# A change to a kernel

A Trainium2 kernel in raw Bass. Each change is traced through the code before it is run; then its result is given, and at the end why.

## The inputs

From the reference program:

~~~python
D_MODEL = 1024
BATCH = 1
SEQ = 128
DEPTH = 2
DEC_BATCH = 1
DEC_SEQ = 256
PAST_LEN = 128
GRID_W = 64
N_EVEN = (DEPTH + 1) // 2
N_ODD = DEPTH // 2
EPS = 1e-6
GN_EPS = 64e-5
ROPE_BASE = 10000.0
Q_BLOCK = 128
H_A = 4
DK_A = 64
DV_A = 128
ALPHA_RANK = 16
GATE_NORM = 16.0
CHUNK = 64
H_B = 8
N_B = 64
W_LORA = 64
A_LORA = 64
G_LORA = 128
H_C = 8
Q_RANK = 256
KV_RANK = 128
NOPE_C = 64
ROPE_C = 32
DV_C = 64
H_D = 4
DH_D = 64
DV_D = 128
N_EXPERTS = 16
N_GROUPS = 4
EXPERTS_PER_GROUP = N_EXPERTS // N_GROUPS
TOP_K = 2
D_FF_EXPERT = 512
MIX_WIDTH = H_A * DV_A + H_B * N_B
EVEN_SPLITS = (H_A * DK_A, H_A * DK_A, H_A * DV_A, H_A * DV_A, 2 * ALPHA_RANK,
               H_B * N_B, H_B * N_B, H_B * N_B, 2 * W_LORA, 2 * A_LORA, G_LORA)
ODD_SPLITS = (Q_RANK, KV_RANK, ROPE_C, H_D * 2 * DH_D, H_D * 2 * DH_D, H_D * DV_D)
EVEN_COLS = sum(EVEN_SPLITS)
ODD_COLS = sum(ODD_SPLITS)
kernel_name = 'hybrid_diffusion_prefix_trunk_step'
~~~

The reference program's inputs, by name, type and shape:

~~~text
x_prompt: float32 [1, 128, 1024]
x_sample: float32 [1, 256, 1024]
state_gla: float32 [1, 1, 2, 4, 64, 128]
state_rwkv: float32 [1, 1, 2, 8, 64, 64]
cache_mla_ckv: float32 [1, 1, 128, 128]
cache_mla_krope: float32 [1, 1, 128, 32]
cache_diff_k: float32 [1, 1, 4, 2, 128, 64]
cache_diff_v: float32 [1, 1, 4, 128, 128]
c: float32 [1, 1024]
c_ctx: float32 [1024]
norm_g: float32 [2, 2, 1024]
w_mod: float32 [2, 1024, 6144]
b_mod: float32 [2, 6144]
ev_w_in: float32 [1, 1024, 3488]
gla_a_up: float32 [1, 2, 16, 256]
gla_a_b: float32 [1, 2, 256]
gla_o_g: float32 [1, 128]
rw_w0: float32 [1, 2, 512]
rw_w2: float32 [1, 2, 64, 512]
rw_a0: float32 [1, 2, 512]
rw_a2: float32 [1, 2, 64, 512]
rw_g2: float32 [1, 128, 512]
rw_kk: float32 [1, 512]
rw_ka: float32 [1, 512]
rw_rk: float32 [1, 8, 64]
rw_gn_g: float32 [1, 512]
rw_gn_b: float32 [1, 512]
ev_w_out: float32 [1, 1024, 1024]
od_w_in: float32 [1, 1024, 1952]
mla_qa_g: float32 [1, 256]
mla_q_up: float32 [1, 256, 768]
mla_kva_g: float32 [1, 128]
mla_kv_up: float32 [1, 128, 1024]
mla_qn_g: float32 [1, 96]
mla_kn_g: float32 [1, 96]
diff_qn_g: float32 [1, 64]
diff_kn_g: float32 [1, 64]
diff_lam: float32 [1, 4, 64]
diff_subln_g: float32 [1, 128]
od_w_out: float32 [1, 1024, 1024]
moe_w_router: float32 [1024, 16]
moe_b_router: float32 [16]
moe_w_gate: float32 [2, 16, 1024, 512]
moe_w_up: float32 [2, 16, 1024, 512]
moe_w_down: float32 [2, 16, 512, 1024]
~~~

## The kernel

This version passes the check below. Parts that the changes do not touch are left out, as marked.

~~~python
import math
from contextlib import ExitStack
import concourse.bass as bass
from concourse import mybir
F32 = mybir.dt.float32
I32 = mybir.dt.int32
ALU = mybir.AluOpType
ACT = mybir.ActivationFunctionType
AX = mybir.AxisListType
P = 128
D = 1024
KD = D // P
TILES = 3
# ... lines 14 to 18 left out
FF = 512
KF = FF // P
SLOTS = 3
CHUNK = KD * 512
# ... lines 23 to 40 left out
CAP = SETS * GRP
# ... lines 42 to 46 left out
FS = 384
# ... lines 48 to 78 left out
def build(nc, io, known):
    seen = {}
    count = {"pe": 0, "act": 0, "dve": 0, "pool": 0}
    with ExitStack() as ctx:
# ... lines 83 to 85 left out
        def sem(name):
            if name not in sems:
                sems[name] = ctx.enter_context(nc.semaphore(name))
            return sems[name]
# ... lines 90 to 109 left out
        PB = ctx.enter_context(nc.psum_tensor("PB", [P, 8, 512], F32))
        cst = sb("cst", NCONST)
        cols = sb("cols", NCOL)
        x = sb("x", TILES * D)
        hT = sb("hT", KD * NTOK)
        ring = sb("ring", SLOTS * CHUNK)
        gate = sb("gate", 2 * 2 * D)
# ... lines 117 to 126 left out
        Hd = nc.dram_tensor("tokens", (NTOK, D), F32, kind="Internal").ap()
        Yd = nc.dram_tensor("expert_out", (ROWS, D), F32, kind="Internal").ap()
# ... lines 129 to 133 left out
        xv = x[:, :].rearrange("p (t d) -> p t d", t=TILES)
        hTv = hT[:, :].rearrange("p (k n) -> p k n", k=KD)
        slot = [ring[:, s * CHUNK:(s + 1) * CHUNK].rearrange("p (k n) -> p k n", k=KD) for s in range(SLOTS)]
        slot_dn = [ring[:, s * CHUNK:(s + 1) * CHUNK].rearrange("p (k n) -> p k n", k=KF) for s in range(SLOTS)]
        gatev = gate[:, :].rearrange("p (c s d) -> p c s d", c=2, s=2)
        mrow = gate[:, 0:D].rearrange("p (b n) -> p b n", b=2)
        scTv = scT[:, :].rearrange("p (k c) -> p k c", c=32)
        zeros = gate[:, D:2 * D]
# ... lines 142 to 179 left out
        rw_gains = gate[:, 3 * D:4 * D]
        g2w = gate[:, 2 * D:2 * D + 512]
        sums = gate[:, 2 * D + 512:3 * D]
# ... lines 183 to 195 left out
        sqb = arena[:, 22352:22352 + D]
# ... lines 197 to 219 left out
        sq2 = take(2 * D).rearrange("p (b n) -> p b n", b=2)
# ... lines 221 to 224 left out
        probT4 = [a[:, 0:512].rearrange("p (h n) -> p h n", h=4) for a in (hd2, probT.rearrange("p b k n -> p (b k n)"))]
        head_items = [("k", kt) for kt in range(4)] + [("q", t) for t in range(TILES)]
        PAIRS = {8: 1, 9: 2}
        probs = u0.rearrange("p (b n) -> p b n", b=4)
        TURNED = [u for u in range(16, 48) if u % 16 < 8 or u % 2]
        PLACE_OF = {u: n % 2 for n, u in enumerate(TURNED)}
        def turned_two_back(u):
            n = TURNED.index(u)
            return TURNED[n - 2] if n > 1 else None
        PAIRS_AT = range(8, 26)
        def turned_in(p):
            return [u for u in TURNED if u // 2 == p]
        def paired(p):
            return 8 <= p < 24 and p % 8 > 3
        mods_units = {16 * t + m: (1, 4 + 3 * t + k) for t in range(TILES) for k, m in enumerate((1, 5, 9)) if 3 * t + k < 8}
        MOD_PAIRS = {p: mods_units[u] for p, u in zip((10, 12, 14, 16, 18), (17, 21, 25, 33, 37))}
        take = carve(0)
        slots_x = take(3 * CHUNK)
        xb = take(2 * D).rearrange("p (b d) -> p b d", b=2)
        XB_LOW = 848
        xT = take(2 * KD * CAP).rearrange("p (b n) -> p b n", b=2)
        sil = take(2 * FS).rearrange("p (b n) -> p b n", b=2)
        hid = take(2 * FS).rearrange("p (b n) -> p b n", b=2)
        hidT = take(2 * KF * CAP).rearrange("p (b n) -> p b n", b=2)
        yb = take(2 * YS).rearrange("p (b d) -> p b d", b=2)
        cmoe = take(NMOE)
        route_w = take(1920)
        mask = small[:, 176:224]
        yg = slots_x[:, 0:6 * D].rearrange("p (c d) -> p c d", c=6)
        htok = take(TILES * D).rearrange("p (t d) -> p t d", t=TILES)
        at_row = take(6 * CAP).rearrange("p (j n) -> p j n", j=6)
        at_block = take(6 * (NE + NX)).rearrange("p (j n) -> p j n", j=6)
        hot = take(2 * TILES * CAP).rearrange("p (e t n) -> p e t n", e=2, t=TILES)
        RING_OF = {4: 0, 5: 1, 2: 2}
        wplace = [ring[:, RING_OF[s] * CHUNK:(RING_OF[s] + 1) * CHUNK] if s in RING_OF else
                  slots_x[:, (0, 1, 3).index(s) * CHUNK:((0, 1, 3).index(s) + 1) * CHUNK] for s in range(6)]
        PLACE = [(4, 5, 3), (1, 2, 0)]
        FIRST = [(0, 1, 4), (2, 3), (5, 6)]
        LOADS = (9, 8, 8, 8, 7, 7)
        SPLIT = 6 * FF
        def weight_rows(place, k, n):
            if place < 6:
                return wplace[place][:, n * k:n * k + n]
            return hT[:, FF * k:FF * k + FF] if k < 6 else gate[:, FF * (k - 6):FF * (k - 5)]
        def M(name):
            a, w = _M[name]
            return cmoe[:, a:a + w]
        def R(rows, name, lo=0, n=None):
# ... lines 273 to 278 stand in the diff
        mods_gap = [(1, 1), (1, 2), (1, 3)]
        stream = [("mod", (0, n), ("modr", 0, n)) for n in range(EARLY_MODS)]
        for g in range(2):
            for n in range(7):
                stream += [("mix", MIX_EIN + n, ("ein", g, n))]
                if g:
                    stream += [("mod", ln, ("modr", *ln)) for ln in mods_chunk.get(n - 1, ())]
            stream += [("mod", ln, ("modr", *ln)) for at, ln in mods_unit.items() if at[0] == g]
        stream += [("mix", MIX_EOUT + n, ("outp", 0, n)) for n in range(2)]
        first, three = len(stream), EARLY_MODS + 7
        stream += [("mod", ln, ("modr", *ln)) for ln in mods_gap]
        stream += [("mix", MIX_OIN + n, ("oin", n)) for n in range(4)]
        stream += [("mod", ln, ("modr", *ln)) for ln in mods_units.values()]
        stream += [("mix", MIX_OOUT + n, ("outp", 1, n)) for n in range(2)]
        where, landed = {}, {}
        cnt = [0] * SLOTS
        third = ("modr", *mods_ein[0])
        lone = [i for i, (kind, ln, name) in enumerate(stream) if kind == "mod" and ln in mods_ein]
        for i, (kind, src, name) in enumerate(stream):
            s = i % 3 if i < three else 2 if i in lone else (i - three - sum(n < i for n in lone)) % 2 if i < first else (i - first) % 3
            cnt[s] += 1
            where[name], landed[name] = s, 16 * cnt[s]
        w_land = [sem(f"w_landed{s}") for s in range(SLOTS)]
        EARLY = 2
        def steps(tag):
            return {n: sem(f"{tag}_{n}") for n in (
                "xT_p", "xT_a", "xT_v", "ga", "gu", "silu", "hid", "hT_p", "hT_v", "dn", "y_a", "y_v")}
        def loop(S, base, stride, land, land_base, rows, stores):
            return dict(S=S, base=base, k=stride, land=land, land_base=land_base, rows=rows, stores=stores)
        def steps_of(L, step, i, c):
            v = L["base"] + c + 1 + EARLY
            return L["S"][step], (v if i is None else i * L["k"] + v)
        def loads_of(L, sems, base, i, c):
            v = base + 16 * (c // L["k"] + 1)
            return sems, (v if i is None else i * 16 + v)
        def stores_of(L, sems, base, i, c):
            v = base + 48 * (c // L["k"] + 1)
            return sems, (v if i is None else i * 48 + v)
        half = NE // 2
        LEADERS = (0, 2, 1)
        def cap_of(c):
            return CAP if c % 2 == 0 and LEAD <= c < LEAD + 2 * FULL else SMALL
        w_place = [sem(f"expert_w_landed{s}") for s in range(6)]
        blk = steps("blk")
        x_land = [sem(f"x_landed{b}") for b in range(2)]
        y_st = [sem(f"y_stored{b}") for b in range(2)]
        base_loop, extra_loop = [], []
        for l in range(2):
# ... lines 327 to 336 left out
        def _(sp):
            owner = [None] * SLOTS
            def load(kind, src, name):
                s = where[name]
# ... lines 341 to 346 left out
                sp.dma_start(ring[:, s * CHUNK:(s + 1) * CHUNK], dram).then_inc(w_land[s], 16)
            def weights(l, m, e, place, landed):
                sp.dma_start(wplace[place], io["w_moe"][l][m][bass.ds(e, 1)].rearrange("e p n -> (e p) n")).then_inc(landed, 16)
# ... lines 350 to 362 left out
            def experts(l):
# ... lines 364 to 385 left out
                sp.wait_ge(*when("htok_p", l, TILES - 1, 1))
                up = io["w_moe"][l][1][LEADERS[2]]
                sp.dma_start(hT[:, :], up[:, 0:SPLIT]).then_inc(sem("seventh_landed"), 16)
                sp.dma_start(gate[:, 0:CHUNK - SPLIT], up[:, SPLIT:CHUNK]).then_inc(sem("seventh_landed"), 16)
                sp.wait_ge(*steps_of(L, "ga", None, 0))
                early(l, 2, LEADERS[1], 0)
                sp.wait_ge(*when("rows", l))
                e3, e4 = expert(slice(3, 4)), expert(slice(4, 5))
                sp.wait_ge(*steps_of(L, "gu", None, 0))
                early(l, 0, e3, 1)
                sp.wait_ge(*steps_of(L, "ga", None, 1))
                early(l, 1, e3, 2)
                sp.wait_ge(*steps_of(L, "gu", None, 1))
                early(l, 2, LEADERS[2], 3)
                sp.wait_ge(*steps_of(L, "dn", None, 0))
                early(l, 0, e4, 4)
                with sp.Fori(1, half - 2) as i:
                    es = [expert(bass.ds(i * 2 + n, 1)) for n in (1, 2, 3, 4)]
                    for n in range(2):
                        up_w(L, l, i, 2 + n, n, es[n + 1])
                        down_w(L, l, i, 1 + n, 1 - n, es[n])
                        gate_w(L, l, i, 3 + n, 1 - n, es[n + 2])
                e13, e14, e15 = [expert(slice(n, n + 1)) for n in range(NE - 3, NE)]
                up_w(L, l, None, NE - 2, 0, e14)
                down_w(L, l, None, NE - 3, 1, e13)
                gate_w(L, l, None, NE - 1, 1, e15)
                up_w(L, l, None, NE - 1, 1, e15)
                down_w(L, l, None, NE - 2, 0, e14)
                down_w(L, l, None, NE - 1, 1, e15)
                n_extra = nc.sync.value_load(xtab[0:1, 31:32], min_val=0, max_val=NX)
                with sp.If(n_extra > 0):
                    X = extra_loop[l]
                    sp.wait_ge(*steps_of(L, "gu", None, NE - 1))
                    sp.wait_ge(*steps_of(L, "dn", None, NE - 1))
                    with sp.Fori(0, NX) as i:
                        e = nc.sync.value_load(xtab[0:1, bass.ds(i + NE, 1)], min_val=0, max_val=NE - 1)
                        for m in range(3):
                            sp.wait_ge(*steps_of(X, ("ga", "gu", "dn")[m], i, -1))
                            weights(l, m, e, PLACE[0][m], X["land"][0][m])
                    sp.wait_ge(*steps_of(X, "gu", None, NX - 1))
                    sp.wait_ge(*steps_of(X, "dn", None, NX - 1))
                if l:
                    sp.wait_ge(*when("y_all", l))
                    return
                for n, item in enumerate(stream[first:first + len(mods_gap)]):
                    sp.wait_ge(*steps_of(L, ("ga", "gu", "gu")[n], None, NE - (2, 2, 1)[n]))
                    load(*item)
# ... lines 433 to 444 stand in the diff
            for item in stream[first + len(mods_gap):]:
                load(*item)
            experts(1)
            for t in range(TILES):
                sp.wait_ge(*when("x_moe", 1, t))
                sp.dma_start(io["y"][t], xv[:, t, :]).then_inc(sem("st_y"), 16)
            sp.wait_ge(sem("st_y"), TILES * 16)
        @block.gpsimd
        def _(pool):
            def dma(dst, src, name):
                pool.dma_start(dst, src).then_inc(sem(name), 16)
            dma(cols[:, :], io["cols"], "ld_cols")
# ... lines 457 to 463 stand in the diff
            dma(aup[64:66, :], io["rows_bias"][3:5], "ld_even")
            for d in range(2):
                dma(aup[16 * d:16 * d + 16, 256 * d:256 * d + 256], io["gla_a_up"][d], "ld_even")
            dma(w2, io["rw_w2"], "ld_even")
            dma(a2, io["rw_a2"], "ld_even")
            dma(g2w, io["rw_g2"], "ld_gain")
            dma(rw_gains, io["rows_gain"][0:1024].partition_broadcast(P), "ld_gain")
            dma(gla_gain, io["rows_gain"][1024:1152].partition_broadcast(P), "ld_gain")
            dma(brout[:, :], io["b_router"].partition_broadcast(P), "ld_router")
            dma(wrout[:, :], io["w_router"], "ld_router")
            def mul(out, a, b, *name):
                nc.gpsimd.tensor_tensor(out, a, b, ALU.mult).then_inc(*tick("pool", *name))
            def level_blocks(g, n, q, v, lvl):
                w = (g, n, q)
                bab = G4[:, 2 * q:2 * q + 2, :].rearrange("p b (j n) -> p b j n", j=2)[:, :, :, 0:64]
                m4 = slice(4 * q, 4 * q + 4)
                pool.wait_ge(*when("G", *w))
                if v > 1:
                    pool.wait_ge(*when("t1", *w, v - 1))
                elif n:
                    pool.wait_ge(*when("ms", g, n - 1, 1))
                mul(LJ8[:, m4, :].rearrange("p (b j) n -> p b j n", b=2), bab,
                    bc(bc(lvl[:, 64 * v:64 * v + 64], 1, 2), 1, 2), "LJ", *w, v)
                if v == 1:
                    XT = XT8[:, m4, :]
                    mul(XT.rearrange("p (b j) n -> p b j n", b=2), bab, bc(bc(lvl[:, 0:64], 1, 2), 1, 2))
                    pool.wait_ge(sem("pool"), count["pool"])
                    nc.gpsimd.tensor_tensor(XT, bc(C("eye"), 1, 4), XT, ALU.subtract).then_inc(*tick("pool", "XT", *w, 0))
            def gla_rows(g, n, i):
                pool.wait_ge(*when("g_exp", g, n))
                mul(tg[:, 0, :], tg[:, 0, :], E[:, i, EQ:EQ + 256])
                mul(tg[:, 1, :], tg[:, 1, :], E[:, i, EK_:EK_ + 256], "gqk", g, n)
            def gla_decayed(g, n, d, step):
                c = (step, 1 - step)[d]
                pool.wait_ge(*when("g_dec", g, n))
                pool.wait_ge(*when("gsum", g, n, step))
                dec = small[:, 16:24].rearrange("p (h c) -> p h c", c=2)[:, :, c]
                mul(SG[:, d, :, :], SG[:, d, :, :], bc(dec, 2, 128), "gS", g, n, step)
            def prep(g, n, a, name, i):
                pool.wait_ge(*when(name, g, n))
                k = tok[n % 2]
                rows = kkn[:, i, :] if a == 0 else E[:, i, ER:ER + 512]
                mul(k[:, a, :], k[:, a, :], rows, "tok" + name, g, n)
            def all_units(g):
                for n, (i, d) in enumerate(units[g]):
                    lvl = C("lvl0") if d == 0 else C("lvl1")
                    more = n + 1 < len(units[g])
# ... lines 511 to 537 left out
            def experts(l):
# ... lines 539 to 542 left out
                def gather(b, cap, col, landed):
                    pool.indirect_dma_start(xb[0:cap, b, :], None, Hd,
                                            bass.IndirectOffsetOnAxis(ap=tab[0:cap, col:col + 1], axis=0),
                                            bounds_check=NTOK - 1, oob_is_err=False).then_inc(landed, 16)
# ... lines 547 to 589 left out
        def _(pe):
# ... lines 591 to 595 left out
            def mm(out, lhsT, rhs, start=True, stop=True, **k):
                return nc.tensor.matmul(out, lhsT, rhs, start=start, stop=stop, **k)
            def tp(out, in_, n=P):
                return nc.tensor.transpose(out, in_, ident[0:n, 0:n])
            def chunk_landed(*name):
                pe.wait_ge(w_land[where[name]], landed[name])
                return slot[where[name]]
            def mod_rows(l, n, h, bank):
                w = slot[where[("modr", l, n)]]
                if h == 0:
                    chunk_landed("modr", l, n)
# ... lines 607 to 609 left out
                if h == 1:
                    ins.then_inc(*tick("pe", "modr", l, n))
# ... lines 612 to 819 left out
            def gram(g, n):
                for q in range(2):
# ... lines 822 to 825 left out
                    first = (6, 4)[q]
                    for b in range(2):
                        claim(first + b, "G", g, n, q)
                    for jj in range(2):
                        T = TT[:, 2 * q + jj, :, :]
                        for a in range(2):
                            for b in range(2):
                                k = slice(64 * b, 64 * b + 64)
                                ins = both(lambda c, r: mm(PB[r, first + b, 256 * jj + 128 * a:256 * jj + 128 * a + 128],
# ... lines 835 to 1032 left out
            def gate_up(L, i, c, b, cap, places=None):
# ... lines 1034 to 1036 left out
                first = FS if cap == CAP else FF // 2
                for m in range(2):
# ... lines 1039 to 1047 left out
                    for k in range(KD):
                        ins = strips(2 + 2 * m + b, xT[:, b, CAP * k:CAP * k + cap], cap, weight_rows(place, k, FF),
                                     slice(0, first), slice(first, FF), k == 0, k == KD - 1)
# ... lines 1051 to 1064 left out
            def down(L, i, c, b, cap, place=None):
# ... lines 1066 to 1073 left out
                for h in range(2):
                    lo, hi = (slice(FS * h, FS * h + FS), slice(YS + 128 * h, YS + 128 * h + 128)) if cap == CAP else \
                        (slice(256 * h, 256 * h + 256), slice(512 + 256 * h, 768 + 256 * h))
                    for k in range(KF):
                        at = cap * k if cap == CAP else 128 * (k % 2) + 64 * (k // 2)
                        ins = strips(6 + h, hidT[:, b, at:at + cap], cap, weight_rows(place, k, D), lo, hi, k == 0, k == KF - 1)
# ... lines 1080 to 1166 left out
            def attend():
# ... lines 1168 to 1207 left out
                        q, kk, vs, n = operands(HEADS4[b][j])
                        ins = mm(PB[:, b % 2, 128 * j:128 * j + 128], q, kk)
                    ins.then_inc(*tick("pe", "sc4", b))
                def turn4(b):
                    pe.wait_ge(*when("prob4", b))
                    claim(2 + b % 2, "probT4", b)
                    for j in range(4):
                        ins = tp(PB[:, 2 + b % 2, 128 * j:128 * j + 128], prob4[b % 2][:, j, :])
                    ins.then_inc(*tick("pe", "pT4", b))
                def values4(b):
                    pe.wait_ge(*when("probT4", b))
                    claim(6 + b % 2, "ov4", b)
                    w = 64 if b < 2 else 128
                    for j in range(4):
                        ins = mm(PB[:, 6 + b % 2, w * j:w * j + w], probT4[b % 2][:, j, :], operands(HEADS4[b][j])[2][0])
                    ins.then_inc(*tick("pe", "pv4", b))
                def mod4(b):
                    for h in range(2):
                        mod_rows(*mods_units[4 * b + 1], h, 5)
                scores4(0)
                scores4(1)
                mod4(0)
                for b in range(4):
                    turn4(b)
                    if b < 2:
                        scores4(b + 2)
                    else:
                        scores(14 + b)
                    values4(b)
                    if b < 3:
                        mod_columns(*mods_units[4 * b + 1], 4, 0)
                    if b < 2:
                        mod4(b + 1)
                for p in PAIRS_AT:
                    for u in (2 * p + 2, 2 * p + 3):
                        if u < 48:
                            scores(u)
                    for u in turned_in(p - 2):
                        values(u)
                    if p in (9, 19):
                        odd_mixed_T(p // 10)
                    for u in turned_in(p - 1):
                        turn(u)
                    if p in MOD_PAIRS:
                        for h in range(2):
                            mod_rows(*MOD_PAIRS[p], h, 5)
                    if p - 1 in MOD_PAIRS:
# ... lines 1255 to 1264 stand in the diff
                    mod_columns(0, n - 1, 2 + (n - 1) % 2, (n - 1) % 2)
# ... lines 1266 to 1277 stand in the diff
                        pe.wait_ge(sem("ld_const_later"), 16)
                    if g and n == 1:
                        even_mixed_T(0, 0, 0)
                        mods_beside(n)
                    if n == 1:
                        for i in range(len(tiles)):
                            lora_T(g, i)
                    if n == 3:
                        prep(g, 0, 0, (4, 5))
                    if n == 4:
                        prep(g, 0, 1, (4, 5))
                    if n == 5:
                        for i in range(len(tiles)):
                            gla_rates(g, i)
                    if g and n != 1:
                        mods_beside(n)
                def mods_beside(n):
                    columns = {1: 4, 2: 4, 3: 7}
                    if n in columns:
                        for ln in mods_chunk[n - 1]:
                            mod_columns(*ln, columns[n], mods_ein.index(ln) % 2)
                    for ln in mods_chunk.get(n, ()):
                        for h in range(2):
                            mod_rows(*ln, h, 5)
                project(("ein", g), tiles, 7, EVEN, ahead)
                for k in range(4):
                    claim(k, *reader[k])
                if g == 0:
                    pe.wait_ge(*when("SG0"))
                    pe.wait_ge(*when("SR0"))
                else:
                    pe.wait_ge(sem("ld_sg"), 4 * 16)
                    pe.wait_ge(sem("ld_sr"), 2 * 16)
                    states_T("state_in", stg)
                    pe.wait_ge(*when("state_in"))
                for n in range(len(units[g])):
                    last = n + 1 == len(units[g])
                    turns(g, n)
                    if n:
                        chain(g, n - 1, 1)
                    gram(g, n)
                    levels(g, n, last)
                    solve(g, n)
                    chain(g, n, 0)
                chain(g, n, 1)
                end("pe", f"units{g}")
                if g == 0:
# ... lines 1325 to 1344 left out
        def _(act):
# ... lines 1346 to 1365 left out
            def square(l, s, t, *ready):
                if ready:
                    act.wait_ge(*when(*ready))
                fn(sqb, xv[:, t, :], ACT.Square, "sq", l, s, t, accum_out=small[:, t:t + 1])
                act.wait_ge(*when("var", "norm", l, s, t))
                fn(small[:, t:t + 1], small[:, t:t + 1], ACT.Sqrt, "root", "norm", l, s, t)
# ... lines 1372 to 1377 left out
            def modulated(l, s, tiles=range(TILES)):
                for t in tiles:
                    act.wait_ge(*when("xnT", l, s, t, 1))
                    cond = 0 if t == 0 else 1
                    for k in range(4, 8):
                        fn(hTv[:, k, t * P:(t + 1) * P], PB[:, 7, 128 * (k - 4):128 * (k - 4) + 128], ACT.Identity,
                           *(("hT", l, s, t, 1) if k == 7 else ()), scale=mulAv[:, l, s, k, cond:cond + 1],
                           bias=modTv[:, l, 24 * s + k, cond:cond + 1])
# ... lines 1386 to 1469 left out
            def mod_row(l, n, bank, b):
                act.wait_ge(*when("modr", l, n))
                fn(mrow[:, b, :], PB[:, bank, :], ACT.Copy, "mrow", l, n)
            def gla_rates(g, i):
                if g == 0:
                    act.wait_ge(*when("ein", 0, 4))
# ... lines 1476 to 1556 left out
            def solve(g, n, first):
# ... lines 1558 to 1560 left out
                if first[n]:
# ... lines 1562 to 1599 left out
                nc.scalar.activation(xT[:, 0, 4 * CAP:8 * CAP], PB[:, 1, 0:4 * CAP], ACT.Copy).then_inc(L["S"]["xT_v"], 1)
                silu(L, None, 0, 0, SMALL)
                rows_copy(L, None, 1, 1)
                silu(L, None, 1, 1, SMALL)
                def rows_of(c):
                    return slice(CAP * RANK[c], CAP * RANK[c] + cap_of(c))
                for c in range(LEAD):
                    rows_copy(L, None, c + 2, c)
                    store(L, None, c, c, rows_of(c), SMALL)
                    silu(L, None, c + 2, c, cap_of(c + 2))
                with act.Fori(1, half - 2) as i:
                    rows_copy(L, i, 2, 0)
                    store(L, i, 0, 0, bass.ds(i * CAP + CAP, CAP), CAP)
                    silu(L, i, 2, 0, CAP)
                    rows_copy(L, i, 3, 1)
                    store(L, i, 1, 1, bass.ds(i * CAP + 7 * CAP, SMALL), SMALL)
                    silu(L, i, 3, 1, SMALL)
                for c in (NE - 2, NE - 1):
                    rows_copy(L, None, c, c % 2)
                    store(L, None, c - 2, c % 2, rows_of(c - 2), cap_of(c - 2))
                    silu(L, None, c, c % 2, SMALL)
                for c in (NE - 2, NE - 1):
                    store(L, None, c, c % 2, rows_of(c), SMALL)
                n_extra = nc.scalar.value_load(xtab[0:1, 31:32], min_val=0, max_val=NX)
                with act.If(n_extra > 0):
                    X = extra_loop[l]
                    for b in range(2):
                        act.wait_ge(*stores_of(L, y_st[b], L["stores"][1], None, NE - 2 + b))
                    with act.Fori(0, NX) as i:
                        rows_copy(X, i, 0, 0)
                        silu(X, i, 0, 0, CAP)
                        store(X, i, 0, 0, bass.ds(i * CAP + XROW, CAP), CAP)
                    act.wait_ge(*stores_of(X, X["stores"][0][0], X["stores"][1], None, NX - 1))
                for b in range(2):
                    act.wait_ge(*stores_of(L, y_st[b], L["stores"][1], None, NE - 2 + b))
                fn(small[:, 254:255], small[:, 75:76], ACT.Copy, "y_all", l)
                if l == 0:
                    for m, ln in enumerate(mods_gap):
                        mod_row(*ln, 2 + m % 2, m % 2)
            def chosen(l, t):
                act.wait_ge(sem(f"combined{t}"), 32 * (l + 1))
                fn(yg[:, t, :], yg[:, t, :], ACT.Copy, "chosen0", l, t, scale=gatek[:, t:t + 1])
            act.wait_ge(sem("ld_cols"), 16)
            act.wait_ge(*when("scT0"))
            fn(scTv[:, :, 0:2], cols[:, COL_C:COL_C + 16].rearrange("p (k c) -> p k c", c=2), ACT.Silu, "scT")
            act.wait_ge(sem("ld_x"), 16)
            square(0, 0, 0)
            for n in range(EARLY_MODS):
# ... lines 1648 to 1656 stand in the diff
                    gla_root(0, 0)
# ... lines 1658 to 1665 stand in the diff
                        act.wait_ge(*when("omix", 0, 0))
                        act.wait_ge(*when("zeros"))
                        act.dma_start(Yd[0:XROW, :].rearrange("(b p) d -> p b d", p=CAP)[SMALL:CAP, :, :], bc(zeros[SMALL:CAP, :], 1, NE))\
                            .then_inc(sem("y_zero"), 16)
                    if g and n == 5:
                        act.dma_start(Yd[XROW:ROWS, :].rearrange("(b p) d -> p b d", p=CAP), bc(zeros[0:CAP, :], 1, NX))\
                            .then_inc(sem("y_zero"), 16)
                    if n == 0:
                        for i in range(len(tiles)):
                            act.wait_ge(*when("ein", g, "evac", 0, i))
                            fn(E[:, i, EWL:EWL + 128], E[:, i, EWL:EWL + 128], ACT.Tanh)
                            fn(E[:, i, EGL:EGL + 128], E[:, i, EGL:EGL + 128], ACT.Tanh, "lora", g, i, scale=0.5)
# ... lines 1678 to 1683 stand in the diff
                        prep(g, 0, 1, (4, 5))
                    if g and 1 < n < 5:
                        mods_beside(n)
                def mods_beside(n):
                    for ln in mods_chunk.get(n, ()):
                        mod_row(*ln, 5, mods_ein.index(ln) % 2)
                copies(("ein", g), tiles, 7, EVEN, E, ahead)
                prep(g, 0, 2, (4, 5))
                for i in range(len(tiles)):
                    gla_rates(g, i)
                first = [i not in [k for k, d in units[g][:n]] for n, (i, d) in enumerate(units[g])]
                for n in range(len(units[g])):
                    turns(g, n)
                    if n and first[n - 1]:
                        chain_out(g, n - 1)
                    levels(g, n, n + 1 == len(units[g]))
                    solve(g, n, first)
                end("act", f"units{g}")
            act.wait_ge(*when("gm", 1, 0))
            act.wait_ge(*when("even", 1, 1))
            fn(tmpE[1], PB[:, 4, :], ACT.Copy, "gmc", 1, 0)
            gla_root(1, 0)
            root("oy", 1, 0)
            end("act", "out_g1")
            for l in range(2):
                if l == 1:
                    odd_prepare()
                    end("act", "odd_prep")
                    exp4(0)
                    exp4(1)
                    for b in range(4):
                        if b < 3:
                            mod_row(*mods_units[4 * b + 1], 5, 0)
                        turned4(b)
                        if b < 2:
                            exp4(b + 2)
                    act.wait_ge(*when("sum4", 3))
                    act.wait_ge(*when("pv4", 3))
                    def weighed(u):
                        m = u % 16
                        n = 384
                        act.wait_ge(*when("nmax", u - u % 2))
                        if u >= 20:
                            v = u - 4
                            act.wait_ge(*when("pT", v) if v % 16 < 8 else when("comb", v) if v % 2 else when("pT", v + 1))
                        if u >= 24:
                            v = u - 8
# ... lines 1731 to 1751 left out
                for t in order[l]:
                    square(l, 1, t, "x_mid", l, t)
                    modulated(l, 1, (t,))
# ... lines 1755 to 1767 left out
                if l == 0:
                    square(1, 0, 0, "x_moe", 0, 0)
                chosen(l, 2)
                end("act", f"moe{l}")
                if l == 0:
                    modulated(1, 0, (0,))
                    for t in (1, 2):
                        square(1, 0, t, "x_moe", 0, t)
                        modulated(1, 0, (t,))
        @block.vector
        def _(dve):
# ... lines 1779 to 1813 left out
            def norm_rows(l, s, t, j):
                v = small[:, t:t + 1]
                dve.wait_ge(*when("sq", l, s, t))
                ts(v, v, 1.0 / D, EPS, ALU.mult, ALU.add, "var", "norm", l, s, t)
                dve.wait_ge(*when("root", "norm", l, s, t))
                step(V.reciprocal(v, v))
                if s:
                    dve.wait_ge(*when("spread", l, 0, 3))
                if j == 2:
                    dve.wait_ge(*when("xnT", l, s, order[l][0] if s else 0, 1))
                ts(xn[:, j % 2, :], xv[:, t, :], v, None, ALU.mult, None, "xn", l, s, t)
            def modulated(l, s, tiles=range(TILES)):
                for t in tiles:
                    cond = 0 if t == 0 else 1
                    dve.wait_ge(*when("xnT", l, s, t, 0))
                    for k in range(4):
                        ts(hTv[:, k, t * P:(t + 1) * P], PB[:, 6, 128 * k:128 * k + 128],
                           mulAv[:, l, s, k, cond:cond + 1], modTv[:, l, 24 * s + k, cond:cond + 1],
                           ALU.mult, ALU.add, *(("hT", l, s, t, 0) if k == 3 else ()))
# ... lines 1833 to 1906 left out
            def gram(g, n):
                d = units[g][n][1]
                tri, lvl_t = (C("tri0"), C("lvl1")) if d == 0 else (C("tri1"), C("lvl0"))
                for q in range(2):
                    first = (6, 4)[q]
                    dve.wait_ge(*when("gram", g, n, q))
                    for b in range(2):
                        tt(G4[:, 2 * q + b, :].rearrange("p (x n) -> p x n", x=4),
                           PB[:, first + b, :].rearrange("p (x n) -> p x n", x=4), bc(tri, 1, 4), ALU.mult,
# ... lines 1916 to 1953 left out
            def solve(g, n, first):
# ... lines 1955 to 1958 left out
                if not first:
# ... lines 1960 to 1962 left out
            def chain(g, n, step, first):
# ... lines 1964 to 1970 left out
                if step and not first:
# ... lines 1972 to 2011 left out
            def residual(l):
# ... lines 2013 to 2020 left out
                for j, t in enumerate(order[l]):
                    cond = 0 if t == 0 else 1
                    for n in range(2):
# ... lines 2024 to 2029 left out
                        xs = xv[:, t, 512 * n:512 * n + 512]
# ... lines 2031 to 2036 left out
                        if j and n == 0:
                            modulated(l, 1, (order[l][j - 1],))
                    if j == 2:
                        end("dve", f"mixer{l}")
                    norm_rows(l, 1, t, j)
                    if j == 0:
                        diagonals(l, 1)
                modulated(l, 1, order[l][2:])
# ... lines 2045 to 2148 left out
                V.tensor_copy(xT[:, b, 4 * CAP:8 * CAP], PB[:, 1, 0:4 * CAP]).then_inc(L["S"]["xT_v"], 1)
# ... lines 2150 to 2154 left out
                V.tensor_tensor(hid[:, b, 0:n], sil[:, b, 0:n], PB[:, 4 + b, 0:n], ALU.mult).then_inc(L["S"]["hid"], 1)
# ... lines 2156 to 2158 left out
                V.tensor_copy(hidT[:, b, 0:KF * cap], PB[:, 0, 0:KF * cap]).then_inc(L["S"]["hT_v"], 1)
# ... lines 2160 to 2163 left out
                V.tensor_copy(yb[:, b, n:2 * n], PB[:, 7, 0:n]).then_inc(L["S"]["y_v"], 1)
# ... lines 2165 to 2197 left out
            def combine(l, t):
# ... lines 2199 to 2204 left out
                tt(xv[:, t, :], xv[:, t, :], y0, ALU.add, "x_moe", l, t)
# ... lines 2206 to 2370 left out
                    tt(o, o, h8(hd[:, 0:512], 4), ALU.add)
                below(0)
                below(1)
                for b in range(4):
                    sums4(b)
                    if b < 2:
                        below(b + 2)
                    elif b == 3:
                        top(16)
                    out4(b)
                    if b < 3:
                        mod_chunk(*mods_units[4 * b + 1], 4)
                    for part in (2 * b, 2 * b + 1):
                        pair_norm(1 + part // 6, part % 6)
                squares(0)
                for p in PAIRS_AT:
                    if p - 2 in MOD_PAIRS:
                        mod_chunk(*MOD_PAIRS[p - 2], 5)
                    if paired(p - 1):
                        combined(2 * p - 1)
                    if 2 * p + 2 < 48:
                        top(2 * p + 2)
                    for u in turned_in(p - 2):
                        out(u)
                    if p == 8:
                        for part in (2, 3, 4):
                            pair_norm(2, part)
                    if p == 9:
                        pair_norm(2, 5)
                    if p == 17:
                        squares(1)
                    if p in (8, 18):
                        subnorm(p // 16)
                    if p in (9, 19):
                        mixed(1, p // 10)
                squares(2)
                subnorm(2)
            step(V.memset(scT[:, :], 0.0), "scT0")
            step(V.memset(zeros, 0.0), "zeros")
            step(V.memset(small[:, 70:80], 0.0))
            norm_rows(0, 0, 0, 0)
            dve.wait_ge(sem("ld_cols"), 16)
            dve.wait_ge(sem("ld_const"), 16)
            for n in range(EARLY_MODS):
                mod_chunk(0, n, 2 + n % 2)
            modulated(0, 0, (0,))
            ahead = [(S[name], EARLY) for S in [blk] + [X["S"] for X in extra_loop] for name in S]
# ... lines 2418 to 2431 stand in the diff
                        for ln in mods_chunk[n - 1]:
                            mod_chunk(*ln, {1: 4, 2: 4, 3: 7}[n])
                    if g and n == 0:
                        mixed(0, 0)
                    if n in (1, 2):
                        for i in range(len(tiles)):
                            dve.wait_ge(*when("ein", g, "evac", n, i))
                    if n == 1:
                        for i in range(len(tiles)):
                            keys(g, i)
                    if n == 2:
                        for i in range(len(tiles)):
# ... lines 2444 to 2449 stand in the diff
                        prep(g, 0, 2)
                    if n == 5:
                        prep(g, 0, "sums", (4, 5))
                        prep(g, 0, 4)
                copies(("ein", g), tiles, 7, EVEN, E, ahead)
                prep(g, 0, 3)
                for i in range(len(tiles)):
                    gla_rates(g, i)
                if g == 0:
                    dve.wait_ge(*when("SG0"))
                    dve.wait_ge(*when("SR0"))
                else:
                    dve.wait_ge(sem("ld_sg"), 4 * 16)
                    dve.wait_ge(*when("state_in_p"))
                    cp(SR, PB[:, 0, :].rearrange("p (h n) -> p h n", h=8), "state_in")
                first = [i not in [k for k, d in units[g][:n]] for n, (i, d) in enumerate(units[g])]
                for n in range(len(units[g])):
                    turns(g, n)
                    if n:
                        chain(g, n - 1, 1, first[n - 1])
                    gram(g, n)
                    levels(g, n, n + 1 == len(units[g]))
                    solve(g, n, first[n])
                    chain(g, n, 0, first[n])
                chain(g, n, 1, first[n])
                end("dve", f"units{g}")
                if g == 0:
                    dve.wait_ge(*when("state_out_p"))
                    cp(stg, PB[:, 0, :].rearrange("p (h n) -> p h n", h=8), "state_out")
                    cp(small[:, 72:73], small[:, 70:71], "state_out_T")
                    meet(dve, "dve", "units0", ("pe", "act", "pool"))
                    gla_squares(0, 0, tmpE[0])
                    rwkv_centered(0, 0, tmpE[0])
                    gla_gated(0, 0)
                    rwkv_scaled(0, 0, tmpE[0])
                    dve.wait_ge(*when("gm", 0, 0))
                    rwkv_gated(0, 0, PB[:, 7, :])
                else:
                    dve.wait_ge(*when("gm", 1, 1))
                    rwkv_gated(1, 1, PB[:, 5, :])
            for l in range(2):
                if l == 1:
                    odd_prepare()
                    attend()
                    end("dve", "attend")
                residual(l)
                if l == 1:
# ... lines 2497 to 2499 left out
                for t in range(TILES):
# ... lines 2501 to 2503 left out
                    if l == 0:
                        if t:
                            modulated(1, 0, (t - 1,))
                        norm_rows(1, 0, t, t)
                if l == 0:
                    modulated(1, 0, (2,))
# ... lines 2510 to 2559 left out
def layout(i):
# ... lines 2561 to 2569 left out
    a["x"] = np.concatenate([i["x_prompt"].reshape(1, P, D), i["x_sample"].reshape(2, P, D)], 0)
# ... lines 2571 to 2578 left out
    for l in range(2):
        for m, n in enumerate(("moe_w_gate", "moe_w_up")):
            a[f"w_moe{l}{m}"] = i[n][l].reshape(NE, KD, P, FF).transpose(0, 2, 1, 3).reshape(NE, P, CHUNK)
        a[f"w_moe{l}2"] = i["moe_w_down"][l].reshape(NE, KF, P, D).transpose(0, 2, 1, 3).reshape(NE, P, CHUNK)
# ... lines 2583 to 2602 left out
_OUTS = {"y": (TILES, P, D), "new_state_gla": (2, 4, 64, 128), "new_state_rwkv": (2, 8, 64, 64), "new_ckv": (P, 128),
# ... lines 2604 to 2610 left out
def kernel(**inputs):
# ... lines 2612 to 2621 left out
    return (y[0:1], y[1:3].reshape(1, 2 * P, D), r["out_new_state_gla"][None, None], r["out_new_state_rwkv"][None, None],
            r["out_new_ckv"][None, None], r["out_new_krope"][None, None], r["out_new_dk"][None, None],
            r["out_new_dv"][None, None])
~~~

## The check

Each version is built for the chip and then run in the instruction-level simulator with its race detector on. The run must end, and the outputs must be finite and agree with the reference within bounds. A version can fail by a data race, a semaphore race, a deadlock, NaN or inf, wrong values, a read of memory that it has not written, or a refusal by the build. The simulator fills memory that was never written with NaN and refuses most reads of bytes that still belong to an earlier tile.

## Change 1, to the kernel above

~~~diff
--- before.py
+++ after.py
@@ -273,6 +273,7 @@
             s, w = _R[name]
             return rows[:, s + lo:s + (w if n is None else lo + n)]
         EARLY_MODS = 4
+        UNREAD = {0: 3, 1: 1, 2: 2}
         mods_unit = {(0, 0): (0, 4), (0, 1): (0, 5), (1, 0): (0, 6), (1, 1): (0, 7), (1, 2): (0, 8), (1, 3): (0, 9)}
         mods_ein = [(0, 10), (0, 11), (1, 0)]
         mods_chunk = {n: [ln] for n, ln in enumerate(mods_ein)}
@@ -433,12 +434,12 @@
             load(*stream[0])
             sp.dma_start(xv[:, 0, :], io["x"][0]).then_inc(sem("ld_x"), 16)
             sp.dma_start(cst[:, 0:NSOON], io["consts"][:, 0:NSOON]).then_inc(sem("ld_const"), 16)
-            for item in stream[1:EARLY_MODS + 1]:
+            for item in stream[1:EARLY_MODS + 3]:
                 load(*item)
             for t in range(1, TILES):
                 sp.dma_start(xv[:, t, :], io["x"][t]).then_inc(sem("ld_x_later"), 16)
             sp.dma_start(cst[:, NSOON:NCONST], io["consts"][:, NSOON:NCONST]).then_inc(sem("ld_const_later"), 16)
-            for item in stream[EARLY_MODS + 1:first]:
+            for item in stream[EARLY_MODS + 3:first]:
                 load(*item)
             experts(0)
             sp.wait_ge(sem(f"combined{TILES - 1}"), 32)
@@ -457,7 +458,7 @@
             nc.gpsimd.memset(aup, 0.0).then_inc(*tick("pool", "aup0"))
             nc.gpsimd.memset(SG, 0.0).then_inc(*tick("pool", "SG0"))
             nc.gpsimd.memset(SR, 0.0).then_inc(*tick("pool", "SR0"))
-            pool.wait_ge(w_land[where["modr", 0, 2]], landed["modr", 0, 2])
+            pool.wait_ge(w_land[where["ein", 0, 0]], landed["ein", 0, 0])
             dma(rowsE, io["rows_even"].partition_broadcast(P), "ld_even")
             pool.wait_ge(*when("aup0"))
             dma(aup[32:35, :], io["rows_bias"][0:3], "ld_even")
@@ -1255,10 +1256,16 @@
                         mod_columns(*MOD_PAIRS[p - 1], 5, 0)
                     if p in PAIRS:
                         tile_pairs(PAIRS[p], 4, 5)
+            def unread(bank, times):
+                pe.wait_ge(sem("ld_x"), 16)
+                for k in range(times):
+                    mm(PB[:, bank, :], xv[:, 0, 0:P], xv[:, 0, 512:D])
             pe.wait_ge(*when("scT"))
             for n in range(EARLY_MODS):
                 for h in range(2):
                     mod_rows(0, n, h, n % 2)
+                if n in UNREAD:
+                    unread(4, UNREAD[n])
                 if n == 1:
                     pe.wait_ge(sem("ld_const"), 16)
                 if n:
@@ -1266,12 +1273,13 @@
                 if n == 1:
                     norm(0, 0, (0,))
             mod_columns(0, EARLY_MODS - 1, 2 + (EARLY_MODS - 1) % 2, (EARLY_MODS - 1) % 2)
+            unread(4, 4)
             for g, tiles in enumerate(((0,), (1, 2))):
                 for t in tiles:
                     for b in range(2):
                         pe.wait_ge(*when("hT", 0, 0, t, b))
                 def ahead(n):
-                    if (g, n) == (0, 0):
+                    if (g, n) == (0, 2):
                         norm(0, 0, (1, 2))
                     if (g, n) == (0, 3):
                         pe.wait_ge(sem("ld_even"), 16 * 7)
@@ -1648,9 +1656,6 @@
                 mod_row(0, n, n % 2, n % 2)
             act.wait_ge(*when("mulA", 0, 0))
             modulated(0, 0, (0,))
-            act.wait_ge(sem("ld_x_later"), 16 * (TILES - 1))
-            square(0, 0, 1)
-            square(0, 0, 2)
             for g, tiles in enumerate(((0,), (1, 2))):
                 if g:
                     silu_gate(0, 0)
@@ -1658,8 +1663,10 @@
                     root("oy", 0, 0)
                     meet(act, "act", "units0", ("pe", "dve", "pool"))
                 def ahead(n):
-                    if (g, n) == (0, 0):
-                        modulated(0, 0, (1, 2))
+                    if (g, n) == (0, 1):
+                        act.wait_ge(sem("ld_x_later"), 16 * (TILES - 1))
+                        square(0, 0, 1)
+                        square(0, 0, 2)
                     if g and n < 2:
                         mods_beside(n)
                     if g and n == 2:
@@ -1678,6 +1685,8 @@
                     if n == 2:
                         for i in range(len(tiles)):
                             root("kk", g, i)
+                    if (g, n) == (0, 2):
+                        modulated(0, 0, (1, 2))
                     if n == 4:
                         prep(g, 0, 0, (4, 5))
                     if n == 5:
@@ -2418,14 +2427,13 @@
             ahead += [(n, 48) for n in y_st + [X["stores"][0][0] for X in extra_loop]]
             for n, (which, value) in enumerate(ahead):
                 V.memset(small[:, 80 + n:81 + n], 0.0).then_inc(which, value)
-            norm_rows(0, 0, 1, 1)
-            norm_rows(0, 0, 2, 2)
             for g, tiles in enumerate(((0,), (1, 2))):
                 if g == 0:
                     step(V.memset(loT[32:64, :, 3, :], 1.0))
                 def ahead(n):
-                    if (g, n) == (0, 0):
-                        modulated(0, 0, (1, 2))
+                    if (g, n) == (0, 1):
+                        norm_rows(0, 0, 1, 1)
+                        norm_rows(0, 0, 2, 2)
                         dve.wait_ge(sem("ld_even"), 16 * 7)
                         dve.wait_ge(sem("ld_const_later"), 16)
                     if g and n in (1, 2, 3):
@@ -2444,6 +2452,8 @@
                             lora_T(g, i)
                         for i in range(len(tiles)):
                             bonus(g, i)
+                    if (g, n) == (0, 2):
+                        modulated(0, 0, (1, 2))
                     if n == 4:
                         prep(g, 0, 0)
                         prep(g, 0, 1)
~~~

### Trace

1. Hunks in diff order.
   - `UNREAD = {0: 3, 1: 1, 2: 2}` is a new Python name.
   - SP: `stream[1:EARLY_MODS + 3]` moves stream items 5 and 6 ahead of the DMAs of x tiles 1 and 2 and of the later constants. It touches ring slots 2 and 0.
   - Pool: the wait before the `rowsE` DMA moves from chunk `modr 0 2` to `ein 0 0`.
   - PE: `unread(bank, times)` adds matmuls into bank 4, reading x tile 0. It is called after mod rows 0, 1 and 2 and before the projection.
   - PE: `norm(0, 0, (1, 2))` moves from `ahead(0)` to `ahead(2)` and uses banks 6 and 7.
   - ACT: the `ld_x_later` wait and squares 1 and 2 move into `ahead(1)`; `modulated` moves to the end part of `ahead(2)`.
   - DVE: `norm_rows` 1 and 2 and the `ld_even` and `ld_const_later` waits move to `ahead(1)`; `modulated` moves to `ahead(2)`, after `bonus`.

2. Are the new matmuls legal? `PB[:, 4, :]` is 512 F32, one 2 KiB bank. The stationary operand `xv[:, 0, 0:P]` is 128 by 128 and the moving operand `xv[:, 0, 512:D]` is 128 by 512. The Trainium skill's page on the PSUM buffer allows up to 512 fp32 output columns, all in one bank, so each matmul fits. With `start=True, stop=True` nothing is accumulated. No space is allocated.

3. Who writes x tile 0 before PE reads it? SP issues `sp.dma_start(xv[:, 0, :], io["x"][0]).then_inc(sem("ld_x"), 16)` right after stream item 0, and `unread` begins with `pe.wait_ge(sem("ld_x"), 16)`. Tiles 1 and 2 use `ld_x_later`, so 16 on `ld_x` can only mean tile 0. The next printed writes to `xv` are in `residual` and `combine`. They follow long chains through later PE ticks, and the TensorE page states that matmuls finish in program order. A later PE tick therefore covers these reads.

4. Can bank 4 collide? Before the projection PE uses banks 0 and 1 for `mod_rows(0, n, h, n % 2)`, 2 and 3 for `mod_columns`, and 6 and 7 for the norm. ACT reads 0 and 1 in `mod_row(0, n, n % 2, n % 2)` and 7 in `modulated`; DVE reads 2, 3 and 6. None of these is bank 4. There are 3 unread matmuls at n=0, 1 at n=1, 2 at n=2, none at n=3, and 4 at the end. The next tenant of bank 4, whether `lora_T`, `prep` or a mod column, must first be written by PE, behind these in order. A reader in bank 4 waits for that tenant's tick, so it cannot meet an unread matmul. No `tick` is attached, so no count moves.

5. Slot order on SP. `three = 11`, so items 0 to 10 use `i % 3`: items 0 to 3 are mod rows in slots 0, 1, 2, 0; item 4 is `ein 0 0` in slot 1, item 5 in slot 2, item 6 in slot 0, item 7 in slot 1. Item 6 needs the slot of item 3, mod row 3. Does PE's mod row 3 need x tiles 1 and 2 or the later constants, now behind item 6? PE before it waits on `scT`, `ld_x`, `ld_const`, mod chunks and the norm of tile 0. ACT before it does `square(0, 0, 0)` and `mod_row`; DVE does `norm_rows(0, 0, 0, 0)` and `mod_chunk`, and the printed waits name `ld_cols` and `ld_const`. Both DMAs on `ld_x` and `ld_const` are issued before item 1. So item 6 is released, and the later loads follow. Item 7 waits only for `ein 0 0` to be consumed. No cycle.

6. Pool's wait: slot 1 gets items 1 and 4, so `landed["ein", 0, 0]` is 32. Could other increments make up 32? Item 4 overwrites item 1's slot, so it goes out after PE has used item 1; item 7 goes out after PE has waited for 32. The value has a single meaning, the same one PE's `chunk_landed` uses. The `ld_even` DMAs now start later, but `ein 0 0` lands without any help from `ld_even`: PE first waits for that at `(0, 3)`.

7. DVE's `ld_even` wait moves from `ahead(0)` to `ahead(1)`. Its first printed use is `keys` in the `n == 1` block, which follows it in the same function. Between its old place and its new one stand `norm_rows` 1 and 2, which read nothing that `ld_even` brings, and the evacuation inside `copies`; those lines are left out, though `copies` is given only E as its target.

8. The statistic handshake in `ahead(1)`: ACT waits `ld_x_later` at 32, squares tile 1, ticks `sq`, waits `var`; DVE waits `sq`, ticks `var`, waits `root`; ACT takes the root; DVE writes `xn[:, 1, :]`. Tile 2 repeats this with `xn[:, 0, :]`, guarded by `xnT` of tile 0, long past. ACT and DVE both meet in the same step n=1, so in this handshake neither waits for a later step of the other. `keys` comes after `xn` on DVE, so `small[:, 1:3]` is finished with.

9. PE's `ahead(2)` needs `xn` from DVE's `ahead(1)`: available. Tile 2's transposes reuse banks 6 and 7, so PE must wait for `hT` of tile 1, made in `ahead(2)` of ACT and DVE. Does that close a cycle? DVE reaches it after `evac` of chunk 2, `lora_T` and `bonus`; ACT after `root("kk", g, i)`, fed by `keys` in DVE's `ahead(1)`. `lora_T` on PE was issued at n=1. If PE called `ahead(n)` before chunk n's matmuls, chunk 2 would be missing. The old code had the same pairing at n=0, with `norm` in PE's `ahead(0)` and `modulated` in ACT's and DVE's, and a pre-chunk call would likely have raised the same conflict there. The body of `project` is left out, but this pairing implies matmuls of n first. No cycle shows.

10. Do banks 6 and 7 hold another tenant at n=2? `lora_T`'s bank is in left-out lines. PE work there goes through `claim`, and DVE drains `lora_T` before `modulated`, so a shared bank would also be freed in time.

11. Is `xn` safe while `keys`, `lora_T` and `bonus` now run before PE reads it? The placement of `xn` is left out; in the old code it already outlived chunk 0. No printed line between its write and PE's read is seen to write over it. Before g=1, PE still waits `hT` for tiles 1 and 2, halves 0 and 1, so the moved results are ready, and g=0 reads only tile 0's columns of `hT`.

12. Weighing: no fault is established. The riskiest new access is the `unread` matmul's read of x tile 0, closed by `pe.wait_ge(sem("ld_x"), 16)`; its write to bank 4 meets no reader. The remaining doubt lies in the unseen placement of `xn` and the unseen bodies of `norm` and `copies`. The forecast is a pass.

Verdict before the run: it passes the check (chance of passing: 83 in 100).

### Result

The version passed the check. It also gave the right result on a Trainium2 chip.

## Why change 1 passed

A near version failed with a data race:

~~~text
RaceCondition: Single-core race (core 0)
WRITE(ring) without proper synchronization with prior op READ(ring) which is PE instruction #9, but this WRITE is only synchronized with PE instructions through #8. The current op is SDMA packets on HWDGE queue of SP (qSPDynamicHW) engines 0,1,2,3,4,5,6,7,8,9,10,11,12,13,14,15 (#5 on engine 0).
Prior Instruction I-1308 :  PE Matmult out=[dt.float32@PB_set+2048:[[4096, 128], [1, 512]]] in=[dt.float32@ring_set:[[12288, 128], [1, 512]], dt.float32@ring_set:[[12288, 128], [1, 128]]] start_tensor_calc=True stop_tensor_calc=True tile_size=(128, 128) tile_position=(0, 0) 
[cut]
~~~

From that version to this one (the hunks that bear on the fault; 4 others are left out):

~~~diff
--- before.py
+++ after.py
@@ -1257,8 +1257,8 @@
                     if p in PAIRS:
                         tile_pairs(PAIRS[p], 4, 5)
-            def unread(bank, n, times):
-                w = slot[where["modr", 0, n]]
+            def unread(bank, times):
+                pe.wait_ge(sem("ld_x"), 16)
                 for k in range(times):
-                    mm(PB[:, bank, :], w[:, k, 0:P], w[:, k, :])
+                    mm(PB[:, bank, :], xv[:, 0, 0:P], xv[:, 0, 512:D])
             pe.wait_ge(*when("scT"))
             for n in range(EARLY_MODS):
@@ -1266,5 +1266,5 @@
                     mod_rows(0, n, h, n % 2)
                 if n in UNREAD:
-                    unread(4, n, UNREAD[n])
+                    unread(4, UNREAD[n])
                 if n == 1:
                     pe.wait_ge(sem("ld_const"), 16)
@@ -1274,5 +1274,5 @@
                     norm(0, 0, (0,))
             mod_columns(0, EARLY_MODS - 1, 2 + (EARLY_MODS - 1) % 2, (EARLY_MODS - 1) % 2)
-            unread(4, EARLY_MODS - 2, 4)
+            unread(4, 4)
             for g, tiles in enumerate(((0,), (1, 2))):
                 for t in tiles:
~~~

The easiest place to break is the operand of the added matmuls. `mod_rows` ends with `ins.then_inc(*tick("pe", "modr", l, n))`, and `unread` comes after it in PE order, so that tick does not cover the reads in `unread`.

In the near version `unread` read `w = slot[where["modr", 0, n]]`. The message's PE #9 writes PB at +2048, which is 4 × 512, bank 4, and reads ring offset 0 with row step 12288 = 3 × 4096, slot 0: the n = 0 call. The writing SDMA is ordered only through PE #8, likely the last matmul of `mod_rows(0, 0, 1, 0)`. The write is likely the load of item 3 (3 % 3 = slot 0), the sixth DMA SP issues, printed as #5 if counted from 0. The waits inside `load` are left out.

The passing version reads `xv[:, 0, 0:P]` and `xv[:, 0, 512:D]` behind `pe.wait_ge(sem("ld_x"), 16)`. Only tile 0's DMA raises `ld_x`, and the next code that appears to rewrite that tile is `residual`, long after; it takes `xs` from `xv`, and its write is in left-out lines. No other printed use of bank 4 comes before the projection. The rule comes from the code and the message: a tick releases a buffer only for reads issued before it. The TensorE page adds that matmuls complete in program order.

The trace in hindsight. The forecast was right. Step 3 decided it: the reads wait on `ld_x`, which has a single producer, and tile 0 is not rewritten early. Step 4 closed bank 4. 

Step 3 also rested on the write in `residual`, which is left out though the step calls it printed, step 5 on the left-out waits in `load`, step 7 on the left-out body of `keys`, steps 9 and 10 on `project`, `norm` and `lora_T`, and step 11 on the left-out placement of `xn`. The run settles in the simulator that the moved norm and `modulated` neither deadlock nor race, and the chip run gave the right result. No chip run of the near version is shown.

To carry over. When matmuls are added after the tick that releases a ring slot, check which buffer they read and whether its next writer waits for a tick issued after those reads.
